# A change to a kernel

A Trainium2 kernel in raw Bass. Each change is traced through the code before it is run; then its result is given, and at the end why.

## The inputs

From the reference program:

~~~python
D_MODEL = 1024
BATCH = 1
SEQ = 512
DEPTH = 2
HEAD_DIM = 64
N_GROUP_HEADS = 4
GROUP_WIDTH = N_GROUP_HEADS * HEAD_DIM
MIX_WIDTH = 4 * GROUP_WIDTH
MLA_Q_RANK = 256
MLA_KV_RANK = 128
MLA_NOPE = 64
MLA_ROPE = 32
MLA_V = 64
SWA_KV_HEADS = 2
SWA_WINDOW = 128
IDX_HEADS = 8
IDX_DIM = 32
DSA_TOPK = 256
FOX_HEADS = 4
D_FF = 4 * D_MODEL
ROPE_THETA = 10000.0
Q_BLOCK = 128
EPS = 1e-6
IN_SPLITS = (
    MLA_Q_RANK, MLA_KV_RANK, MLA_ROPE,
    GROUP_WIDTH, SWA_KV_HEADS * HEAD_DIM, SWA_KV_HEADS * HEAD_DIM,
    GROUP_WIDTH, GROUP_WIDTH, GROUP_WIDTH, IDX_HEADS * IDX_DIM, IDX_DIM, IDX_HEADS,
    GROUP_WIDTH, GROUP_WIDTH, GROUP_WIDTH, FOX_HEADS,
)
IN_WIDTH = sum(IN_SPLITS)
DEPTH_2 = 1
DN_HEADS = 8
DN_DK = 128
DN_DV = 128
DN_QK_WIDTH = DN_HEADS * DN_DK
DN_WIDTH = DN_HEADS * DN_DV
CONV_K = 4
CHUNK = 64
DIL_CONFIGS = ((128, 1), (512, 4), (2048, 16))
HEADS_PER_GROUP = 4
ATTN_HEADS = HEADS_PER_GROUP * len(DIL_CONFIGS)
ATTN_HEAD_DIM = 64
def setup_inputs(seed=0):
    out = dict(first_inputs(seed))
    for name, value in second_inputs(seed + 1).items():
        if name != "x":
            out[name + "_2"] = value
    return out
def setup_inputs(seed=0):
    import zlib
    import numpy as np
    out = dict(_drawn_inputs(seed))
    spreads = {}
    factors = {'mla_q_norm': 8.0,
     'mla_kv_norm': 5.834,
     'swa_sinks': 8.0,
     'fox_b_f': 2.816,
     'norm_w_2': 6.739,
     'ada_b_2': 7.878,
     'a_log_2': 2.984,
     'dn_norm_w_2': 8.0,
     'final_norm_w_2': 2.79}
    for name, (base, spread) in spreads.items():
        noise = np.random.default_rng([zlib.crc32(name.encode()), seed]).standard_normal(out[name].shape)
        drawn = base * np.exp(spread * noise) if base else spread * noise
        out[name] = __import__('jax').numpy.asarray(drawn.astype(out[name].dtype))
    for name, factor in factors.items():
        out[name] = (out[name] * factor).astype(out[name].dtype)
    return out
~~~

## The kernel

This version passes the check below. Parts that the changes do not touch are left out, as marked.

~~~python
import itertools
from contextlib import ExitStack, contextmanager
import numpy as np
import concourse.bass as bass
from concourse import mybir
F32 = mybir.dt.float32
F32R = mybir.dt.float32r
BF16 = mybir.dt.bfloat16
ACT = mybir.ActivationFunctionType
ALU = mybir.AluOpType
AX_X = mybir.AxisListType.X
P = 128
S = 512
D = 1024
T = S // P
KD = D // P
DEPTH = 2
# ... lines 18 to 31 left out
VALUES_W = V_MLA + 256
def tok(name):
    return PLACE[name]
QA, KA, BQ, BK, CQ, CK, QI, KI, DQ, DK = 0, 4, 8, 10, 12, 14, 16, 18, 19, 21
# ... lines 36 to 40 left out
SPLIT_RING = 3
SLOT = 1056
PAIR_SLOT = 1088
class Chain:
    def __init__(self, eng, sem):
        self.eng, self.sem, self.n = eng, sem, 0
# ... lines 47 to 51 left out
    for _ in range(n):
        pe.matmul(bank[:, 0:P], ident_half[:], ident_half[:], start=True, stop=True)
class WeightRing:
    def __init__(self, nc, ctx):
        self.buf = ctx.enter_context(nc.sbuf_tensor("weight_ring", [P, RING, SLOT], F32))
        self.pairs = ctx.enter_context(nc.sbuf_tensor("weight_pairs", [P, SPLIT_RING, 2, PAIR_SLOT], F32R))
        self.landed = [ctx.enter_context(nc.semaphore(f"weights_landed_{i}")) for i in range(RING)]
        self.rounded = ctx.enter_context(nc.semaphore("weights_rounded"))
        self.split = ctx.enter_context(nc.semaphore("weights_split"))
# ... lines 61 to 109 left out
    def sems(self):
# ... lines 111 to 116 left out
def stage(nc, names):
    with ExitStack() as ctx:
        sems = [ctx.enter_context(nc.semaphore(n)) for n in names.split()]
        yield sems
        clear(nc, sems)
class Part:
    def __init__(self, nc, ctx):
        self.nc, self.ctx, self.block, self.made = nc, ctx, None, []
    def sems(self, prefix, names):
# ... lines 126 to 144 left out
def spread(ap, axis, n):
    ap = ap.unsqueeze(axis)
    shape = list(ap.shape)
    shape[axis] = n
    return ap.broadcast_to(shape)
Q_NORM, KV_NORM, PER_LAYER = 0, 2, 4
def opening(nc, sb, psum, weights, x, operand, small, a):
    ident = sb("ident", [P, P])
# ... lines 153 to 155 left out
    ident_half = sb("ident_half", [P, P], BF16)
# ... lines 157 to 159 left out
    sinks = sb("sinks", [P, DEPTH, 4])
# ... lines 161 to 167 left out
    with ExitStack() as ctx:
        early = ctx.enter_context(nc.sbuf_tensor("early_root", [P, 1], F32))
        window = ctx.enter_context(nc.sbuf_tensor("window", [P, 2 * P], F32))
# ... lines 171 to 174 left out
        with stage(nc, TAIL_SEMS + " filled cleared masked formed gains_landed vectors_landed others_landed "
                   "vectors_turned stored halved x_landed_0 x_landed_1 x_landed_2 x_landed_3") as sems, nc.Block() as block:
            filled, cleared, masked, formed, gains_landed, vectors_landed, others_landed, vectors_turned, stored, halved = sems[-14:-4]
# ... lines 178 to 246 left out
            def _(act):
                act.wait_ge(filled, 2)
                act.activation(early[:], eps[:], ACT.Sqrt)
                for t in range(T):
                    act.wait_ge(x_landed[t], 16)
                    norm.square(act, t)
                    norm.root(act, t)
                for t in range(T - 1):
                    norm.high(act, t)
                weights.high(act, 1 - SPLIT_RING)
                norm.high(act, T - 1)
                act.wait_ge(stored, 1)
                act.activation(silu_c[:], cols[:, 8:16], ACT.Silu)
            @block.tensor
            def _(pe):
                pe.wait_ge(masked, 1)
                pe.wait_ge(halved, 1)
                keep_busy(pe, psum[:, 7, :], ident_half, 40)
                for t in range(T):
                    norm.turn(pe, t)
                    if t < T - 1:
                        keep_busy(pe, psum[:, 7, :], ident_half, 12)
                pe.wait_ge(norm.low_rows, 2)
                pe.wait_ge(gains_landed, 16 * 2 * DEPTH)
                n = DEPTH * PER_LAYER
                pe.transpose(psum[:, 0, 0:n], gain_rows[:], ident[0:n, 0:n]).then_inc(vectors_turned, 1)
                pe.wait_ge(vectors_landed, 16 * 5)
                pe.transpose(psum[:, 1, 0:64], vec_rows[:], ident[0:64, 0:64])
                pe.transpose(psum[:, 1, 64:160], conv_rows[:], ident[0:96, 0:96]).then_inc(vectors_turned, 1)
                pe.wait_ge(norm.low_rows, 4)
                keep_busy(pe, psum[:, 2, :], ident_half, 60)
            @block.gpsimd
            def _(pool):
                own = Chain(pool, masked)
                pool.wait_ge(filled, 1)
                own(pool.affine_select(out=ident[:], in_=ident[:], compare_op=ALU.not_equal, fill=1.0, base=0,
                                       pattern=[[-1, P]], channel_multiplier=1))
                pool.wait_ge(filled, 4)
                own(pool.affine_select(out=causal[:], in_=causal[:], compare_op=ALU.is_ge, fill=MASKED, base=S - P,
                                       pattern=[[-1, S]], channel_multiplier=1))
                own(pool.affine_select(out=window[:], in_=window[:], compare_op=ALU.is_ge, fill=MASKED, base=P,
                                       pattern=[[-1, 2 * P]], channel_multiplier=1))
                own(pool.affine_select(out=window[:], in_=window[:], compare_op=ALU.is_gt, fill=MASKED, base=0,
                                       pattern=[[1, 2 * P]], channel_multiplier=-1))
    return ((ident, ones, causal, (ident_half, causal_half, window_half), gate_forms, eps),
            (gains, sinks, forget_bias), (cols, conv_cols, head_vecs, gate_row, silu_c))
TAIL_SEMS = ("gain_landed tile_done summed gated squared totalled rooted renormed squared_again rooted_again scaled turned "
             "high_rows low_rows tail_own")
class Norm:
    def __init__(self, psum, x, weights, ident, eps, small, work, operand, sems, again=None, ident_half=None):
        self.ident_half = ident_half
        self.SLOTS, self.TURNS = work.shape[1] - 1, 2
        self.psum, self.x, self.weights, self.ident, self.eps = psum, x, weights, ident, eps
        self.rows, self.gain, self.operand = work[:, 0:self.SLOTS, :], work[:, self.SLOTS, :], operand
        self.halves = [small[:, 0:4], small[:, 4:8]]
        self.total, self.root_of, self.rstd = small[:, 8:12], small[:, 12:16], small[:, 16:20]
# ... lines 303 to 397 left out
class Residual(Norm):
    def products(self, pe, start, lhs, chunks, per_half, written=None, freed=None, between=None):
        psum, weights = self.psum, self.weights
# ... lines 401 to 407 left out
        psum, weights = self.psum, self.weights
# ... lines 409 to 438 left out
    def add(self, dve, c, t, end, gate=None):
# ... lines 440 to 447 left out
        if gate is not None:
            row, buf = gate
# ... lines 450 to 452 left out
            dve.tensor_tensor(buf[:, n % 2, :], prod, row[:, cols], ALU.mult).then_inc(self.gated, 1)
# ... lines 454 to 494 left out
        if self.operand is not None:
            weights.high(act, end - SPLIT_RING + 1)
            self.high(act, T - 1)
class Job:
    def __init__(self, scores, width, mask, scale, values, sink=None, sinks=None):
# ... lines 500 to 516 stand in the diff
    def _(pe):
        def scores(p):
            pair = (2 * p, 2 * p + 1)
            if freed is not None and p < len(freed[1]):
                pe.wait_ge(freed[0], freed[1][p])
            for j in pair:
                if j >= SB:
                    pe.wait_ge(powered, j - SB + 1)
            for i in range(len(jobs[2 * p].scores)):
                for j in pair:
                    lhs, rhs = jobs[j].scores[i]
                    pe.matmul(psum[:, j % SB, 0:jobs[j].width], lhs, rhs, start=(i == 0), stop=False)
            for j in pair:
                first = jobs[j].width - jobs[j].mask.shape[1]
                pe.matmul(psum[:, j % SB, first:jobs[j].width], ident_half[:], jobs[j].mask, start=False,
# ... lines 532 to 538 stand in the diff
                    elif split_copies:
                        pe.wait_ge(copied_act, p)
                    else:
                        pe.wait_ge(copied_act, j - 1)
                for b in range(jobs[j].width // P):
                    mm = pe.transpose(psum[:, TB + j % 2, b * P:(b + 1) * P],
                                      probs[:, j % PB, b * P:(b + 1) * P], ident[:])
                mm.then_inc(turned, 1)
        def values(p):
# ... lines 548 to 578 stand in the diff
                    pe.wait_ge(sem, count_needed)
            if 0 <= p - VALUES < pairs:
                values(p - VALUES)
            if p == TURN:
                for sem, count_needed in turns_ready:
                    pe.wait_ge(sem, count_needed)
            if 0 <= p - TURN < pairs:
# ... lines 586 to 593 stand in the diff
        def largest(j):
            dve.wait_ge(scored, j + 1)
            dve.tensor_reduce(stats[:, 4, j:j + 1], psum[:, j % SB, 0:jobs[j].width], AX_X, ALU.max).then_inc(found, 1)
        def shift(j):
            job = jobs[j]
            dve.wait_ge(found, j + 1)
            if job.sink is None:
                dve.tensor_scalar(stats[:, 0, j:j + 1], stats[:, 4, j:j + 1], -job.scale, None,
                                  ALU.mult).then_inc(shifted, 1)
# ... lines 603 to 615 stand in the diff
            dve.wait_ge(turned, j + 1)
# ... lines 617 to 637 stand in the diff
            dve.tensor_tensor(low, psum[:, OUT + run % 2, :], high.bitcast(F32), ALU.subtract).then_inc(stored_low, 1)
        count, step, needed, picked = besides or (0, None, 0, None)
        n_besides = 0
        def beside(p, times):
            nonlocal n_besides
            for _ in range(times):
# ... lines 644 to 650 left out
        for p in range(pairs + STORE + 1):
            if count and p == needed:
                assert n_besides == count
                dve.wait_ge(besides_done, count)
            if p < pairs:
                largest(2 * p)
# ... lines 657 to 678 stand in the diff
            act.wait_ge(shifted, j + 1)
            if j >= PB:
                act.wait_ge(turned, j - PB + 1)
            act.activation(probs[:, j % PB, 0:job.width], psum[:, j % SB, 0:job.width], ACT.Exp,
                           bias=stats[:, 0, j:j + 1], scale=job.scale,
                           accum_out=stats[:, 1, j:j + 1]).then_inc(powered, 1)
        def copy(j):
            w = jobs[j].width
            act.wait_ge(turned, j + 1)
            if j >= 2:
# ... lines 689 to 695 stand in the diff
            if 0 <= p - TURN < pairs:
                copy(2 * (p - TURN))
                if not split_copies:
                    copy(2 * (p - TURN) + 1)
# ... lines 700 to 712 stand in the diff
        w = weights.take(pe)
        for kk in range(w[0].shape[1]):
            if written is not None:
                pe.wait_ge(written, k + 1)
            for t in range(T):
                tile = slice(t * P, (t + 1) * P)
# ... lines 719 to 723 left out
def product_by_channels(pe, psum, banks, weights, pair, chunks, written=None):
# ... lines 725 to 728 left out
        for h, bank in enumerate(banks):
# ... lines 730 to 738 left out
def rows(w, k0, kk, c0, c1):
# ... lines 740 to 745 left out
class OutputProducts:
    def __init__(self, part, prefix, psum, x, weights, ident, ident_half, eps, small, work, lhs, per_half):
        self.per_half, self.weights, self.lhs, self.psum = per_half, weights, lhs, psum
        self.block = part.block
        self.tail = Residual(psum, x, weights, ident, eps, small, work, lhs, part.sems(prefix, TAIL_SEMS),
                             ident_half=ident_half)
        self.first = self.start = None
    def first_half(self, pe, stored_low, banks_freed):
        k, self.start = 0, self.weights.taken
        for i in range(self.per_half):
            w = self.weights.take(pe)
            for kk in range(w[0].shape[1]):
                if k == 0:
                    pe.wait_ge(*banks_freed)
                pe.wait_ge(stored_low, k + 1)
# ... lines 761 to 777 left out
        def _(sp):
            weights.send(sp, start + 1)
            sp.wait_ge(*rows_read)
            tail.load_gain(sp, gain_row)
            weights.send(sp, start + 2 * per_half - 1)
            tail.gain_loaded(sp)
        @self.block.tensor
        def _(pe):
            finish_woven(self.first)
            tail.second_half(pe, self.lhs, KD, per_half)
        @self.block.scalar
        def _(act):
            tail.finish_act(act, start, per_half)
        @self.block.vector
        def _(dve):
            tail.finish_dve(dve, start, per_half)
# ... lines 794 to 805 left out
def layers(nc, psum, x, operand, weights, consts, vectors, plans, small, besides_last, a):
    ident, ones, causal, (ident_half, causal_half, window), gate_forms, eps = consts
    all_gains, all_sinks, all_forget_bias = vectors
    table_rows = nc.inline_tensor(tables(), name="position_tables")
    for l, (_, n_out, n_down) in enumerate(plans):
        lay = ExitStack()
        def sb(name, shape, ctx=lay, dtype=F32):
            return ctx.enter_context(nc.sbuf_tensor(f"{name}_{l}", shape, dtype))
        gains = all_gains[:, l * PER_LAYER:(l + 1) * PER_LAYER]
        sinks = all_sinks[:, l, :]
        forget_bias = all_forget_bias[:, l:l + 1]
        last = l == DEPTH - 1
        with part(nc) as layer:
            with ExitStack() as mix:
                values = sb("values", [P, T, VALUES_W], mix)
# ... lines 821 to 827 left out
                with ExitStack() as ctx:
                    n_selected, held, scores_ready, turns_ready, values_ready, picked = front(
                        layer, f"front_{l}", psum, weights, operand, turned, values, sb("latents", [P, T, LATENT_W], ctx), gates,
                        chosen, gains, forget_bias[:, 0:1], gate_forms, small, ident, ident_half, causal,
                        sb("position_table", [P, TABLE_W], ctx)[:], table_rows,
                        sb("latent_t", [P, 3, 2, S], ctx, F32R)[:], sb("gate_work", [P, 3, S], ctx)[:], best, select)
                mixed = operand
                with ExitStack() as ctx:
                    jobs = layer_jobs(turned, values, gates, kept, causal_half, window, sinks)
# ... lines 837 to 847 stand in the diff
                              output.fill(stored_low, (powered, n_jobs)))
                output.rest((scored, n_jobs // 4), a["norm2"][l:l + 1, :])
            besides = besides_last() if last else (None, None)
            with ExitStack() as ctx:
                hidden = sb("hidden", [P, KH, 2, S], ctx, F32R)
                work = sb("mlp_work", [P, 3, D], ctx)
                mlp(layer, f"mlp_{l}", (output.tail.low_rows, 2 * T), psum, x, weights, operand, hidden, KH, work, n_down // 2,
# ... lines 855 to 857 left out
class Modulation:
    LAG, SLOTS = 2, 3
# ... lines 860 to 874 left out
    def add(self, dve):
        i = self.n_added
        if i < self.count:
            k, part = i // 3, i % 3
            row, total = self.buf[:, i % self.SLOTS, :], self.sums[:, part, :]
# ... lines 880 to 888 left out
class UpProjection:
    B = 3
    def __init__(self, psum, weights, turned_x, hidden, n, work, start, sems, summed=None):
        self.summed = summed
        self.psum, self.weights, self.turned_x, self.hidden, self.n, self.start = psum, weights, turned_x, hidden, n, start
        flat = work[:].rearrange("p r d -> p (r d)").rearrange("p (b s) -> p b s", s=S)
        self.relu, self.square = flat[:, 0:self.B], flat[:, self.B:2 * self.B]
        self.rectified, self.squared, self.rounded, self.low = sems
# ... lines 897 to 937 left out
def mlp(part, prefix, input_ready, psum, x, weights, operand, hidden, n, work, per_half, ident, ident_half, eps, small, gain_row,
        besides=(None, None)):
# ... lines 940 to 947 left out
    sems, block = part.sems(prefix, names), part.block
# ... lines 949 to 954 left out
        _, masks = besides[0]
# ... lines 956 to 961 left out
    def _(sp):
        for f in range(n):
            weights.send(sp, start + f + 1)
            if f == 0:
                sp.wait_ge(*input_ready)
            if modulation is not None:
                modulation.send(sp)
        weights.send(sp, second)
        if modulation is not None:
            sp.dma_start(gate_row[:], gate_source.to_broadcast([P, D])).then_inc(biases_landed, 16)
        for f in range(n):
            weights.send(sp, second + f + 1)
            if modulation is not None:
                modulation.send(sp)
        weights.send(sp, down + per_half // 2)
        sp.wait_ge(low, n)
        tail.load_gain(sp, gain_row)
        if modulation is not None:
            sp.wait_ge(modulation.added, modulation.count)
            for i, row in enumerate(bias_rows):
                sp.dma_start(biases[:, i, :], row.to_broadcast([P, D])).then_inc(biases_landed, 16)
        weights.send(sp, end - 1)
        tail.gain_loaded(sp)
    if masks is not None:
        @block.gpsimd
        def _(pool):
            pool.wait_ge(*input_ready)
            masks(pool, Chain(pool, masked))
# ... lines 990 to 1020 left out
    def _(pe):
        pe.wait_ge(*input_ready)
        up_1.products(pe)
        for c in range(2):
            pe.wait_ge(rectified_1, n - 4 + 4 * c)
            product_by_tokens(pe, psum, 4 * c, weights, hidden, per_half, n, low_1)
        up.products(pe)
        tail.products(pe, down, hidden, n, per_half, low, ((rectified, n - 4), (rectified, n)), rows_between)
    @block.scalar
    def _(act):
        up_1.rectify(act)
        for i in range(first_down, second):
            weights.high(act, i)
        up.rectify(act)
        tail.finish_act(act, down, per_half)
    @block.vector
    def _(dve):
        up_1.squares(dve, modulation)
        for c in range(2):
            for i in range(per_half):
                weights.low(dve, first_down + c * per_half + i)
            dve.wait_ge(weights.items_done, first_down + (c + 1) * per_half)
            for t in range(T):
                cols = slice(c * 512, (c + 1) * 512)
                dve.tensor_tensor(x[:, t, cols], psum[:, 4 * c + t, :], x[:, t, cols], ALU.add).then_inc(summed_1, 1)
        up.squares(dve, modulation)
        dve.wait_ge(summed_1, 2 * T)
        tail.finish_dve(dve, down, per_half, None, between)
# ... lines 1049 to 1051 left out
SWAPPED = (BK, BQ, BQ + 1, CQ, CQ + 1, CK, CK + 1)
PAIR_TILES = ((KI, BK), (QI, QI + 1), (BQ, BQ + 1), (CQ, CQ + 1), (CK, CK + 1), (DQ, DQ + 1), (DK, DK + 1))
PAIR_COLS = (("ki", "ki", "ki", "ki", "bk"), ("qi",), ("bq",), ("cq_",), ("ck_",), ("dq",), ("dk",))
TOKEN_COLS = dict(A=("cv", "w"), B=("cq", "ckv", "kr", "f"), C=("bv", "dv"))
LATENT_W = 420
FRONT = ([("pair", 0), ("pair", 1)] + [("tokens", "A")] + [("pair", 2), ("pair", 3), ("pair", 4)] + [("tokens", "B")]
         + [("pair", 5), ("pair", 6), ("ukv", None), ("uq", None), ("tokens", "C")])
TABLE_W = 4 * S + P
def tables():
# ... lines 1061 to 1064 left out
    found = np.zeros((P, TABLE_W), np.float32)
# ... lines 1066 to 1094 left out
def front(part, prefix, psum, weights, operand, turned, values, lat, gates, chosen, gains, forget_bias, gate_forms, small, ident, ident_half, causal,
# ... lines 1096 to 1109 left out
    n_ring = len(SWAPPED)
# ... lines 1111 to 1125 left out
    sems, block, held = part.sems(prefix, names), part.block, {}
# ... lines 1127 to 1129 left out
     kr_permuted, kr_sined, q_permuted, q_sined, pool_own, copied_bk) = sems
# ... lines 1131 to 1164 left out
    def _(pe):
# ... lines 1166 to 1170 left out
        def dense():
            for kind, which, i, last, slot, d in steps():
# ... lines 1173 to 1181 left out
                elif kind == "tokens":
# ... lines 1183 to 1185 left out
                    per, width = w[0].shape[1], w[0].shape[2]
# ... lines 1187 to 1348 left out
    def _(dve):
        own = Chain(dve, dve_own)
# ... lines 1351 to 1432 left out
        def turn_q():
            for s in range(2):
                for hh in range(2):
                    h = 2 * s + hh
                    dve.wait_ge(q_permuted, h + 1)
                    dve.wait_ge(roped_pool, n_ring + 1 + (1 if h == 3 else 0))
                    dve.tensor_tensor(q_tmp(h), psum[64:96, 2 * ((9 + s) % 2) + hh, :], sin_32[64:96],
                                      ALU.mult).then_inc(q_sined, 1)
# ... lines 1441 to 1444 left out
    def _(pool):
        own = Chain(pool, pool_own)
        own(pool.memset(turned[0:64, KA, :], 0.0))
        pool.wait_ge(table_landed, 16)
        for r, tile in enumerate(SWAPPED):
# ... lines 1450 to 1453 left out
            if tile == BK:
                own(pool.tensor_tensor(turned[64:128, BK + 1, :], x[64:128], other[64:128], ALU.add))
                pool.tensor_tensor(x[0:64], x[0:64], other[0:64], ALU.add).then_inc(roped_pool, 1)
            else:
                pool.tensor_tensor(x, x, other, ALU.add).then_inc(roped_pool, 1)
        pool.wait_ge(tokens_stored, 2 * T)
        pool.wait_ge(squared, 2 * T)
        pool.tensor_copy(spread_f.rearrange("p t (h c) -> p t h c", h=4),
                         spread(lat[:, :, LATENT_W - 4:LATENT_W], 3, 32)).then_inc(repeated, 1)
# ... lines 1463 to 1465 left out
        for h in (1, 2, 3):
            own(pool.tensor_tensor(keys_rope(h), keys_rope(0), q_tmp(KR_TMP), ALU.add))
        pool.tensor_tensor(keys_rope(0), keys_rope(0), q_tmp(KR_TMP), ALU.add).then_inc(roped_pool, 1)
        for h in range(4):
            pool.wait_ge(q_permuted, h + 1)
# ... lines 1471 to 1478 stand in the diff
    per_tile = 2 * TOP_K // 8 + 1
    def step(dve, i):
        t, i = 1 + i // per_tile, i % per_tile
        s = chosen[:, t - 1, 0:(t + 1) * P]
        if i == per_tile - 1:
# ... lines 1484 to 1488 left out
def layer_jobs(turned, values, gates, chosen, causal, window, sinks):
    jobs = []
    for group in JOB_ORDER:
        for pair in range(2):
# ... lines 1493 to 1536 left out
GROUPS = 3
# ... lines 1538 to 1563 left out
    before, sums_of_taps, squares, soft, sigmoids, scratch = work
# ... lines 1565 to 1586 left out
        def _(sp):
            sp.dma_start(x_kept[:], x[:]).then_inc(x_stored, 16)
            weights.send(sp, end)
            sp.wait_ge(x_stored, 16)
# ... lines 1591 to 1774 left out
        def _(pool):
            pool.wait_ge(x_stored, 16)
            for c in range(2 * H):
                if c < H:
                    pool.wait_ge(evicted, c + 1)
                    src = tokens(k_tok, c)
                else:
                    pool.wait_ge(activated, c + 1)
                    src = by_token(tiles[c])
                if c >= H + NSQ:
                    pool.wait_ge(turned, c - NSQ + 1)
                elif c >= NSQ:
                    pool.wait_ge(reduced, c - NSQ + 1)
                pool.tensor_tensor(by_token(squares[c % NSQ]), src, src, ALU.mult).then_inc(squared, 1)
def woven(order, held=None, **programs):
# ... lines 1790 to 1796 left out
    for _ in program:
# ... lines 1798 to 1813 left out
def delta(nc, psum, weights, turned_x, spilled, staging, q_t, k_t, k_tok, v_tok, decay_rows, beta_t, tok_cols, last_decay,
# ... lines 1815 to 1822 left out
    READ, OUT, ADDED, DENSE, SLOTS = 3, 4, 5, 6, 3
    start = weights.taken
    pairs = n_dense // 2
# ... lines 1826 to 2225 left out
def row_gate_products(part, psum, weights, pair, pair_ready, merged, gate_ready, bank_free):
    start = weights.taken
    end = start + KD
    times_done, = part.sems("rows", "times_done")
    block = part.block
    @block.sync
    def _(sp):
        weights.send(sp, end)
    @block.tensor
    def _(pe):
        pe.wait_ge(*pair_ready)
        for c in range(0, KD, 2):
            pe.wait_ge(*bank_free[c // 2])
            product_by_channels(pe, psum, ((c + 4) % 8, (c + 5) % 8), weights, pair, KD)
    @block.scalar
    def _(act):
        for c in range(KD):
            weights.high(act, start + c + 1)
    @block.vector
    def _(dve):
        for c in range(KD):
            weights.low(dve, start + c + 1)
            dve.wait_ge(weights.items_done, start + 2 * (c // 2) + 2)
            dve.wait_ge(gate_ready, c + 1)
            dve.tensor_tensor(merged[:, c, :], psum[:, (c + 4) % 8, :], merged[:, c, :], ALU.mult).then_inc(times_done, 1)
# ... lines 2251 to 2259 left out
def second_items(w_in, w_proj_a, w_proj_b, w_out):
    one = lambda w: w.rearrange("o r c -> (o r) c")
    win, wa, wb, wout = (one(w) for w in (w_in, w_proj_a, w_proj_b, w_out))
    KB = wb.shape[0] // P
# ... lines 2264 to 2271 left out
def second_part(nc, psum, x, turned_x, weights, consts, vectors, masks, plan, small, out, a):
    ident, ones, causal, (ident_half, causal_half, window), gate_forms, eps = consts
    cols, conv_cols, head_vecs, gate_row, silu_c = vectors
    decay_mask, level_masks, window_incl_half, residues_half = masks
    _, n_conv, n_out, KB = plan
    n_conv += weights.taken
    with ExitStack() as all2:
        def sb(name, shape, ctx=all2, dtype=F32):
            return ctx.enter_context(nc.sbuf_tensor(name, shape, dtype))
# ... lines 2281 to 2299 left out
                                    (sb("before", [P, 3, S + 3], c2), sb("tap_sums", [P, 2, S], c2), [b[:, i, :] for b in (sb("squares", [P, 2, S], c2),
                                      x[:, 3, :].rearrange("p (i s) -> p i s", i=2)) for i in range(2)],
                                     sb("soft", [H, 2, S], c2), sb("sigmoids", [2 * H, S], c2)[:],
                                     (x[0:H, 0, :].rearrange("p (a s) -> p a s", a=2), x[0:H, 2, 0:4 * T], x[0:H, 1, 0:S],
                                      x[0:H, 1, S:2 * S])), n_conv, (x, x_kept))
# ... lines 2305 to 2317 left out
        with ExitStack() as ctx:
            y_pair = sb("y_pair", [P, KD, 2, S], ctx, F32R)
            q = sb("q_dilated", [P, KB, S], ctx)
            stats = sb("stats_2", [P, 5, 2 * GROUPS * 2 * T], ctx)
            y = x[:].rearrange("p t d -> p (t d)").rearrange("p (c s) -> p c s", s=S)[:, 0:KB, :]
            k = k_t[:, 0:KB, :]
            v = q_t.rearrange("p c s -> p (c s)")[:, 0:T * KB * P].rearrange("p (t c) -> p t c", t=T)
            with part(nc) as merge:
                stored, v_stored, low, gate_ready = projected_and_gated(
                    merge, psum, weights, turned_x, v_tok, q_t, y_pair, merged, k_t.rearrange("p c s -> p (c s)"), spilled, cols,
                    ident, sb("o_stats", [P, 4, T * H], ctx), y, q, k, v, KB)
# ... lines 2329 to 2335 stand in the diff
                        merge, scores_done, powers_done, psum, weights, turned_x, q_t, k, spilled[2 * H:2 * H + KB], y, y_pair,
                        stats, sb("lse", [4, GROUPS, S], c2), sb("top", [4, 2, S], c2), sb("pair", [4, 2, P], c2), ident, KB)
                merged_and_last_products(
                    merge, gate_stored, banks_weighed, y_low, z_weighted, psum, weights, y_pair, KB, q_t, merged, turned_x, x,
                    x_kept, ident, eps, small, qk[:].rearrange("p n s -> p (n s)")[:, D:6 * D].rearrange("p (r d) -> p r d", d=D),
                    n_out // 2, a["final_norm_w_2"].rearrange("(o d) -> o d", o=1), gate_row, qk[:, 0:2, :], out)
PROJECT_ORDER = ("dense dense gated dense gated dense gated dense gated dense gated dense gated dense gated dense gated dense gated "
                 "dense gated dense dense dense dense dense gated dense dense dense").split()
def projected_and_gated(part, psum, weights, operand, o_tok, z, y_pair, gate_a, junk, spilled, cols, ident, o_stats, v_t, q, k, v, C):
    base = weights.taken
    pairs = 3 * C // 2
    N_STATS = T * H
    order = PROJECT_ORDER
    found = [(dst[:, c, :], c // 2) for dst in (v_t, q, k) for c in range(C)]
    def by_head(ap):
        return ap.rearrange("p (h c) -> p h c", h=H)
    (z_landed, gate_landed, stored, o_squared, o_mean, o_root, o_own, o_scaled, z_ready, turned, gated, high, low, v_turned,
     v_stored, gate_ready) = part.sems("heads", "z_landed gate_landed stored o_squared o_mean o_root o_own o_scaled z_ready "
                                       "turned gated high low v_turned v_stored gate_ready")
    block = part.block
    @block.sync
    def _(sp):
        sp.dma_start(z, spilled[0:H].rearrange("c p s -> p c s")).then_inc(z_landed, 16)
        def dense():
            for d in range(2 * pairs):
                weights.send(sp, base + d + 1)
                if d == 12:
                    sp.wait_ge(turned, H)
                    sp.dma_start(gate_a, spilled[H:2 * H].rearrange("c p s -> p c s")).then_inc(gate_landed, 16)
                yield
        woven(order, dense=dense())
    @block.tensor
    def _(pe):
        def dense():
            for p in range(pairs):
                if p >= 2:
                    pe.wait_ge(stored, 2 * (p - 1))
# ... lines 2373 to 2409 left out
    def _(act):
# ... lines 2411 to 2423 left out
        def gated_steps():
# ... lines 2425 to 2445 left out
            for c in range(C):
# ... lines 2447 to 2449 left out
                act.activation(v[:, :, c * P:(c + 1) * P], psum[:, 4 + c % 4, :].rearrange("p (t c) -> p t c", t=T),
                               ACT.Copy).then_inc(v_stored, 1)
# ... lines 2452 to 2458 left out
    def _(dve):
        own = Chain(dve, o_own)
# ... lines 2461 to 2464 left out
        def gated_steps():
# ... lines 2466 to 2472 left out
            for t in range(T):
                o = by_head(o_tok[:, t, :])
                dve.tensor_tensor(o, o, spread(o_stats[:, 3, t * H:(t + 1) * H], 2, P), ALU.mult).then_inc(o_scaled, 1)
            yield
            for half in range(2):
# ... lines 2478 to 2483 left out
                for h in range(4 * half, 4 * half + 4):
                    dve.wait_ge(high, h + 1)
                    dve.tensor_tensor(y_pair[:, h, 1, :], z[:, h, :], y_pair[:, h, 0, :].bitcast(F32),
                                      ALU.subtract).then_inc(low, 1)
# ... lines 2488 to 2490 left out
def dilated_attention(part, ready, freed, psum, q, k, v, y, stats, C, window_incl, causal, residues, ident, ident_half, sb):
    jobs = []
    for g in range(GROUPS):
        for pair in range(2):
            for b, i in itertools.product(range(T), (2 * pair, 2 * pair + 1)):
# ... lines 2496 to 2499 left out
                keys = slice(blocks[0] * P, (b + 1) * P)
                mask = (window_incl[:, 2 * P - w:2 * P], causal[:], residues[:])[g]
                jobs.append(Job([(q[r:r + 64, c, b * P:(b + 1) * P], k[r:r + 64, c, keys])], w, mask, 64 ** -0.5,
                                [v[:, kb, c * P + r:c * P + r + 64] for kb in blocks]))
    stores = [(permuted(y[:, c, :], c // 2), lambda bank, g=c // 2: in_order(bank, g), None)
# ... lines 2505 to 2512 stand in the diff
def gate_and_merge_weights(part, scores_done, powers_done, psum, weights, operand, gate_b, z, spilled_z, y, y_pair, stats, lse, top, pair, ident, C):
    base = weights.taken
    order = GATE_ORDER
    (z_landed, stored, logged, z_ready, weighted, turned, dve_own, summed_lse, powered, spread_done, weighed, high,
     low) = part.sems("merge", "z_landed stored logged z_ready weighted turned dve_own summed_lse powered spread_done "
                      "weighed high low")
    block = part.block
    @block.sync
    def _(sp):
        sp.wait_ge(*scores_done)
        sp.dma_start(z, spilled_z.rearrange("c p s -> p c s")).then_inc(z_landed, 16)
        weights.send(sp, base + KD)
        sp.wait_ge(z_landed, 16)
    @block.tensor
    def _(pe):
        def dense():
            for p in range(KD // 2):
                if p == 0:
                    pe.wait_ge(*powers_done)
                if p >= 2:
                    pe.wait_ge(stored, 2 * (p - 1))
# ... lines 2534 to 2542 left out
        def merge():
# ... lines 2544 to 2571 left out
    def _(act):
# ... lines 2573 to 2582 left out
        def merge():
# ... lines 2584 to 2601 left out
    def _(dve):
        own = Chain(dve, dve_own)
# ... lines 2604 to 2607 left out
        def merge():
# ... lines 2609 to 2649 left out
    def _(pool):
        for c in range(C):
            pool.wait_ge(z_ready, c + 1)
            pool.tensor_tensor(y[:, c, :], y[:, c, :], z[:, c, :], ALU.mult).then_inc(weighted, 1)
    return stored, weighed, low, weighted
def merged_and_last_products(part, gate_stored, banks_weighed, y_low, z_weighted, psum, weights, y_pair, C, gate_b, merged, operand, x, x_kept, ident, eps, small, work, per_half,
# ... lines 2656 to 2658 left out
    sems = part.sems("last", TAIL_SEMS + " x_landed gate_taken merged_done high low out_landed")
    block = part.block
# ... lines 2661 to 2663 left out
    def _(sp):
        weights.send(sp, start + 1)
        sp.wait_ge(y_low, C)
        sp.dma_start(x[:], x_kept[:]).then_inc(x_landed, 16)
        weights.send(sp, last)
        sp.wait_ge(z_weighted, C)
        tail.load_gain(sp, gain_row)
        weights.send(sp, last + 2 * per_half)
        for t in range(T):
            sp.wait_ge(tail.scaled, t + 1)
            sp.dma_start(out[0, t * P:(t + 1) * P, :], tail.rows[:, t % T, :]).then_inc(out_landed, 16)
        sp.wait_ge(out_landed, 16 * T)
    @block.tensor
    def _(pe):
        for c in range(0, KD, 2):
            if c < 4:
                pe.wait_ge(gate_stored, 6 + c)
            else:
                pe.wait_ge(banks_weighed, C)
            product_by_channels(pe, psum, (c, c + 1), weights, y_pair, C, y_low if c == 0 else None)
        tail.products(pe, last, operand, KD, per_half, low, ((gate_taken, T), (gate_taken, KD)))
    @block.scalar
    def _(act):
        def round_merged(c):
            act.wait_ge(merged_done, c + 1)
            act.activation(operand[:, c, 0, :], merged[:, c, :], ACT.Copy).then_inc(high, 1)
        for c in range(KD):
            weights.high(act, start + c)
            if c >= 2:
                round_merged(c - 2)
        round_merged(KD - 2)
        round_merged(KD - 1)
        tail.finish_act(act, last, per_half)
    @block.vector
    def _(dve):
        def rest(c):
            dve.wait_ge(high, c + 1)
            dve.tensor_tensor(operand[:, c, 1, :], merged[:, c, :], operand[:, c, 0, :].bitcast(F32),
                              ALU.subtract).then_inc(low, 1)
        for c in range(KD):
            weights.low(dve, start + c)
            dve.wait_ge(weights.items_done, start + 2 * (c // 2) + 2)
            dve.tensor_tensor(gate_b[:, c, :], psum[:, c, :], gate_b[:, c, :], ALU.mult).then_inc(gate_taken, 1)
            dve.wait_ge(gate_taken, c + 1)
            dve.tensor_tensor(merged[:, c, :], merged[:, c, :], gate_b[:, c, :], ALU.add).then_inc(merged_done, 1)
            if c:
                rest(c - 1)
        rest(KD - 1)
        dve.wait_ge(low, KD)
        dve.wait_ge(x_landed, 16)
        tail.finish_dve(dve, last, per_half, (gate_row, products))
def program(nc, a, out):
    with ExitStack() as ctx:
        def sb(name, shape, dtype=F32, ctx=ctx):
            return ctx.enter_context(nc.sbuf_tensor(name, shape, dtype))
        psum = ctx.enter_context(nc.psum_tensor("psum", [P, 8, 512], F32))
# ... lines 2720 to 2760 left out
~~~

## The check

Each version is built for the chip and then run in the instruction-level simulator with its race detector on. The run must end, and the outputs must be finite and agree with the reference within bounds. A version can fail by a data race, a semaphore race, a deadlock, NaN or inf, wrong values, a read of memory that it has not written, or a refusal by the build. The simulator fills memory that was never written with NaN and refuses most reads of bytes that still belong to an earlier tile. The race detector takes semaphore waits and drains, with what follows from them, as order. Queue order serves between TensorE's matmuls and transposes, except in the row-tile case below; on another engine it does not order a compute instruction's write after an earlier compute instruction's read, whatever the distance. It also counts as data races, when nothing orders them, two engines on one PSUM bank and 32-partition quadrant, reads included; two matmuls from different row tiles of one tiling mode into one bank and quadrant; and two Pool instructions in which different Q7 cores both read or both write the same 16 partitions, the cores being counted from each operand's start partition. A wait on an engine's compute instruction covers its earlier compute instructions. Most reads of SBUF or PSUM bytes last written under another tensor's name are refused, padding included.

## Change 1, to the kernel above

~~~diff
--- before.py
+++ after.py
@@ -500,17 +500,17 @@
         self.scores, self.width, self.mask, self.scale = scores, width, mask, scale
         self.values, self.sink, self.sinks = values, sink, sinks
 RUN = 8
-TURN, VALUES, SINKS, FINISH, FLIP, STORE = 2, 3, 4, 7, 8, 9
-def attention(block, psum, jobs, stores, ident, ident_half, probs, probs_t, o_rows, stats, sems, besides=None, ready=(),
+HOLD, TURN, VALUES, STORE = 1, 3, 4, 8
+def attention(block, psum, jobs, stores, ident, ident_half, probs, probs_t, stats, sems, besides=None, ready={},
               freed=None, turns_ready=(), values_ready=(), held=None, fill=None):
-    (scored, found, shifted, powered, turned, copied_act, copied_dve, valued, normed, flipped, stored, stored_low,
+    (scored, found, shifted, powered, inverted, normed, normed_dve, turned, copied_act, copied_dve, valued, stored, stored_low,
      dve_own, besides_done, sink_shifted, sink_powered) = sems
     in_pairs = stores[0][2] is not None
     split_copies = besides is None
     n, pairs, runs = len(jobs), len(jobs) // 2, len(jobs) // RUN
     SB, PB = 4, probs.shape[1]
     TB, OUT = 4, 6
-    with_sinks = [r for r in range(runs) if jobs[RUN * r].sinks is not None]
+    with_sinks = [p for p in range(pairs) if jobs[2 * p].sinks is not None]
     def at_run(p, lag):
         return (p - lag) // 4 if p >= lag and (p - lag) % 4 == 0 and (p - lag) // 4 < runs else None
     @block.tensor
@@ -532,7 +532,7 @@
                           stop=True).then_inc(scored, 1)
         def turn(p):
             for j in (2 * p, 2 * p + 1):
-                pe.wait_ge(powered, j + 1)
+                pe.wait_ge(normed_dve if j % 2 else normed, p + 1)
                 if p:
                     if split_copies and j % 2:
                         pe.wait_ge(copied_dve, p)
@@ -548,31 +548,26 @@
             run = 2 * p // RUN
             if run >= 2 and 2 * p % RUN == 0:
                 pe.wait_ge(stored_low if in_pairs else stored, run - 1)
-            for j in (2 * p, 2 * p + 1):
-                if split_copies and j % 2:
-                    pe.wait_ge(copied_dve, p + 1)
-                elif split_copies:
-                    pe.wait_ge(copied_act, p + 1)
-                else:
-                    pe.wait_ge(copied_act, j + 1)
-                col = 64 * (j % RUN)
-                nb = len(jobs[j].values)
-                for b, v in enumerate(jobs[j].values):
-                    mm = pe.matmul(psum[:, OUT + run % 2, col:col + 64], probs_t[:, j % 2, b * P:(b + 1) * P], v,
-                                   start=(b == 0), stop=(b == nb - 1))
-                mm.then_inc(valued, 1)
-        def flip(run):
-            pe.wait_ge(normed, run + 1)
-            for t in range(T):
-                mm = pe.transpose(psum[:, OUT + run % 2, t * P:(t + 1) * P], o_rows[:, run % 2, t * P:(t + 1) * P],
-                                  ident[:])
-            mm.then_inc(flipped, 1)
-        for sem, count_needed in ready:
-            pe.wait_ge(sem, count_needed)
+            pair = (2 * p, 2 * p + 1)
+            if split_copies:
+                pe.wait_ge(copied_act, p + 1)
+                pe.wait_ge(copied_dve, p + 1)
+            else:
+                pe.wait_ge(copied_act, 2 * p + 2)
+            tile = slice(P * (p % T), P * (p % T + 1))
+            nb = len(jobs[2 * p].values)
+            for b in range(nb):
+                for h, j in enumerate(pair):
+                    mm = pe.matmul(psum[64 * h:64 * h + 64, OUT + run % 2, tile], jobs[j].values[b],
+                                   probs_t[:, j % 2, b * P:(b + 1) * P], start=(b == 0), stop=(b == nb - 1))
+                    if b == nb - 1:
+                        mm.then_inc(valued, 1)
         for p in range(pairs + STORE + 1):
+            for sem, count_needed in ready.get(p, ()):
+                pe.wait_ge(sem, count_needed)
             if p < pairs:
                 scores(p)
-            if p == TURN - 1 and held is not None:
+            if p == HOLD and held is not None:
                 finish_woven(held["pe"])
             if p == VALUES:
                 for sem, count_needed in values_ready:
@@ -586,8 +581,6 @@
                 turn(p - TURN)
             if fill is not None and p in (pairs + TURN - 1, pairs + VALUES - 1):
                 fill(pe)
-            if at_run(p, FLIP) is not None:
-                flip(at_run(p, FLIP))
     @block.vector
     def _(dve):
         own = Chain(dve, dve_own)
@@ -603,13 +596,10 @@
             else:
                 dve.scalar_tensor_tensor(out=stats[:, 0, j:j + 1], in0=stats[:, 4, j:j + 1], scalar=-job.scale,
                                          in1=job.sink, op0=ALU.mult, op1=ALU.min).then_inc(shifted, 1)
-        def shift_sinks(run):
-            js = slice(RUN * run, RUN * (run + 1))
-            def by_pair(ap):
-                return ap.rearrange("p (t h) -> p t h", h=2)
-            dve.wait_ge(shifted, RUN * (run + 1))
-            dve.tensor_tensor(by_pair(stats[:, 3, js]), by_pair(stats[:, 0, js]), spread(jobs[RUN * run].sinks, 1, T),
-                              ALU.subtract).then_inc(sink_shifted, 1)
+        def shift_sinks(p):
+            js = slice(2 * p, 2 * p + 2)
+            dve.wait_ge(shifted, 2 * p + 2)
+            dve.tensor_tensor(stats[:, 3, js], stats[:, 0, js], jobs[2 * p].sinks, ALU.subtract).then_inc(sink_shifted, 1)
         def copy(p):
             j = 2 * p + 1
             w = jobs[j].width
@@ -617,21 +607,19 @@
             if p:
                 dve.wait_ge(valued, j - 1)
             dve.tensor_copy(probs_t[:, 1, 0:w], psum[:, TB + 1, 0:w]).then_inc(copied_dve, 1)
-        def finish(run):
-            js = slice(RUN * run, RUN * (run + 1))
-            dve.wait_ge(valued, RUN * (run + 1))
+        def invert(p):
+            js = slice(2 * p, 2 * p + 2)
+            dve.wait_ge(powered, 2 * p + 2)
             total = stats[:, 1, js]
-            if run in with_sinks:
-                dve.wait_ge(sink_powered, with_sinks.index(run) + 1)
+            if p in with_sinks:
+                dve.wait_ge(sink_powered, with_sinks.index(p) + 1)
                 own(dve.tensor_tensor(stats[:, 4, js], total, stats[:, 3, js], ALU.add))
                 total = stats[:, 4, js]
-            own(dve.reciprocal(stats[:, 2, js], total))
-            if run >= 2:
-                dve.wait_ge(flipped, run - 1)
-            def by_job(ap):
-                return ap.rearrange("p (j c) -> p j c", j=RUN)
-            dve.tensor_tensor(by_job(o_rows[:, run % 2, :]), by_job(psum[:, OUT + run % 2, :]),
-                              spread(stats[:, 2, js], 2, 64), ALU.mult).then_inc(normed, 1)
+            dve.reciprocal(stats[:, 2, js], total).then_inc(inverted, 1)
+            j = 2 * p + 1
+            row = probs[:, j % PB, 0:jobs[j].width]
+            dve.wait_ge(inverted, p + 1)
+            dve.tensor_scalar(row, row, stats[:, 2, j:j + 1], None, ALU.mult).then_inc(normed_dve, 1)
         def store_low(run):
             dve.wait_ge(stored, run + 1)
             high, _, low = stores[run]
@@ -657,22 +645,22 @@
                 largest(2 * p + 1)
                 shift(2 * p)
                 shift(2 * p + 1)
+                if p in with_sinks:
+                    shift_sinks(p)
                 beside(p, 6)
-            if p == TURN - 1 and held is not None:
+            if 0 <= p - 1 < pairs:
+                invert(p - 1)
+            if p == HOLD and held is not None:
                 finish_woven(held["dve"])
-            if at_run(p, SINKS) in with_sinks:
-                shift_sinks(at_run(p, SINKS))
             if split_copies and 0 <= p - TURN < pairs:
                 copy(p - TURN)
-            if at_run(p, FINISH) is not None:
-                finish(at_run(p, FINISH))
             if in_pairs and at_run(p, STORE) is not None:
                 store_low(at_run(p, STORE))
     @block.scalar
     def _(act):
-        def power_sinks(run):
-            js = slice(RUN * run, RUN * (run + 1))
-            act.wait_ge(sink_shifted, with_sinks.index(run) + 1)
+        def power_sinks(p):
+            js = slice(2 * p, 2 * p + 2)
+            act.wait_ge(sink_shifted, with_sinks.index(p) + 1)
             act.activation(stats[:, 3, js], stats[:, 3, js], ACT.Exp).then_inc(sink_powered, 1)
         def power(j):
             job = jobs[j]
@@ -689,7 +677,7 @@
                 act.wait_ge(valued, j - 1)
             act.activation(probs_t[:, j % 2, 0:w], psum[:, TB + j % 2, 0:w], ACT.Copy).then_inc(copied_act, 1)
         def store(run):
-            act.wait_ge(flipped, run + 1)
+            act.wait_ge(valued, RUN * (run + 1))
             out, bank_view, _ = stores[run]
             act.activation(out, bank_view(psum[:, OUT + run % 2, :]), ACT.Copy).then_inc(stored, 1)
         for p in range(pairs + STORE + 1):
@@ -700,13 +688,19 @@
             if p < pairs:
                 power(2 * p)
                 power(2 * p + 1)
-            if p == TURN - 1 and held is not None:
+                if p in with_sinks:
+                    power_sinks(p)
+            if p == HOLD and held is not None:
                 finish_woven(held["act"])
-            if at_run(p, SINKS) in with_sinks:
-                power_sinks(at_run(p, SINKS))
             if at_run(p, STORE) is not None:
                 store(at_run(p, STORE))
-ATTENTION_SEMS = ("scored found shifted powered turned copied_act copied_dve valued normed flipped stored stored_low "
+    @block.gpsimd
+    def _(pool):
+        for j in range(0, n, 2):
+            pool.wait_ge(inverted, j // 2 + 1)
+            rows = probs[:, j % PB, 0:jobs[j].width]
+            pool.tensor_scalar(rows, rows, stats[:, 2, j:j + 1], None, ALU.mult).then_inc(normed, 1)
+ATTENTION_SEMS = ("scored found shifted powered inverted normed normed_dve turned copied_act copied_dve valued stored stored_low "
                   "dve_own besides_done sink_shifted sink_powered")
 def product_by_tokens(pe, psum, bank, weights, lhs, n_items, chunks, written=None, k=0):
     for i in range(n_items):
@@ -837,11 +831,12 @@
                     n_jobs = len(jobs)
                     stores = [(mixed[:, c, 0, :], lambda bank: bank, mixed[:, c, 1, :]) for c in range(KD)]
                     sems = layer.sems(f"mix_{l}", ATTENTION_SEMS)
-                    scored, powered, stored_low = sems[0], sems[3], sems[11]
+                    scored, powered, stored_low = sems[0], sems[3], sems[12]
                     output = OutputProducts(layer, f"out_{l}", psum, x, weights, ident, ident_half, eps, small,
                                             flat_turned[:, 0:3 * D].rearrange("p (r d) -> p r d", d=D), operand, n_out // 2)
-                    attention(layer.block, psum, jobs, stores, ident, ident_half, sb("probs", [P, 6, S], ctx),
-                              sb("probs_t", [P, 2, S], ctx), sb("o_rows", [P, 2, S], ctx),
+                    probs_t = sb("probs_t", [P, 2, S], ctx)
+                    sb("kept_free", [P, T * LATENT_W + TABLE_W - 2 * S], ctx)
+                    attention(layer.block, psum, jobs, stores, ident, ident_half, sb("probs", [P, 8, S], ctx), probs_t,
                               sb("stats", [P, 5, n_jobs], ctx), sems,
                               (select[0] - n_selected, lambda dve, i: select[1](dve, n_selected + i), 3 * n_jobs // 8, picked),
                               scores_ready, None, turns_ready, values_ready, held,
@@ -1471,8 +1466,9 @@
             own(pool.tensor_tensor(query_rope(h), query_rope(h), cos_32[64:96], ALU.mult))
             pool.wait_ge(q_sined, h + 1)
             pool.tensor_tensor(query_rope(h), query_rope(h), q_tmp(h), ALU.add).then_inc(roped_pool, 1)
-    scores_ready = ((raw_stored, 2 * len(PAIR_TILES) + 8), (q_sined, 4), (roped_pool, n_ring + 1 + 4), (copied_bk, 32))
-    turns_ready = ((tokens_stored, 2 * T + T // 2),)
+    scores_ready = {0: ((raw_stored, 2 * len(PAIR_TILES) + 8), (q_sined, 2), (roped_pool, n_ring + 1 + 2), (copied_bk, 32)),
+                    T: ((q_sined, 4),)}
+    turns_ready = ((roped_pool, n_ring + 1 + 4), (tokens_stored, 2 * T + T // 2))
     values_ready = ((stored_dve, T - T // 2), (values_stored, 2))
     return n_selected, held, scores_ready, turns_ready, values_ready, (selected, n_selected)
 def select_keys(chosen, kept, best):
@@ -2329,7 +2325,7 @@
                 times_done = row_gate_products(merge, psum, weights, y_pair, (low, H), merged, gate_ready,
                                                ((v_stored, KB), (v_stored, KB), (stored, 3 * KB), (stored, 3 * KB)))
                 scores_done, powers_done = dilated_attention(
-                    merge, ((stored, 3 * KB), (v_stored, KB)), (times_done, (KD - 2, KD)), psum, q, k, v, y, stats, KB,
+                    merge, {0: ((stored, 3 * KB), (v_stored, KB))}, (times_done, (KD - 2, KD)), psum, q, k, v, y, stats, KB,
                     window_incl_half, causal_half, residues_half, ident, ident_half, sb)
                 with ExitStack() as c2:
                     gate_stored, banks_weighed, y_low, z_weighted = gate_and_merge_weights(
@@ -2505,8 +2501,8 @@
               for c in range(C)]
     sems = part.sems("dilated", ATTENTION_SEMS)
     with ExitStack() as c2:
-        attention(part.block, psum, jobs, stores, ident, ident_half, sb("probs2", [P, 6, 2 * P], c2),
-                  sb("probs_t2", [P, 2, 2 * P], c2), sb("o_rows2", [P, 2, S], c2), stats, sems, None, ready, freed)
+        attention(part.block, psum, jobs, stores, ident, ident_half, sb("probs2", [P, 8, 2 * P], c2),
+                  sb("probs_t2", [P, 2, 2 * P], c2), stats, sems, None, ready, freed)
     scored, powered = sems[0], sems[3]
     return (scored, len(jobs)), (powered, len(jobs))
 GATE_ORDER = "dense merge dense merge dense merge dense merge dense merge dense merge dense merge dense".split()
~~~

### Trace

1. Hunks in order.
   - Constants: HOLD=1, TURN=3, VALUES=4, STORE=8. `o_rows`, `flipped` and `flip` go. `inverted` and `normed_dve` are added, and `with_sinks` counts pairs.
   - PE `turn`: waits on `normed`/`normed_dve`.
   - PE `values`: writes [64,128] outputs at partitions 0 and 64 of bank OUT+run%2. `ready` becomes a dict keyed by p.
   - DVE: `shift_sinks(p)`, and `invert(p)`, which also scales the odd row.
   - ACT: `power_sinks(p)`; `store` waits on `valued`.
   - Pool: new program that scales the even rows.
   - `layers`: `stored_low` is sems[12]; order is probs_t, `kept_free`, probs (8 slots), stats.
   - `front`: `scores_ready` needs only q_sined 2 and roped_pool n_ring+3 at p=0, and q_sined 4 at p=T. `turns_ready` gains roped_pool n_ring+5.
   - Dilated call: a dict for `ready`, probs2 with 8 slots, no o_rows2.

2. Semaphore names. ATTENTION_SEMS reads scored 0, found 1, shifted 2, powered 3, inverted 4, normed 5, normed_dve 6, turned 7, copied_act 8, copied_dve 9, valued 10, stored 11, stored_low 12. The unpack in `attention` has the same order. sems[3] is still `powered` and sems[12] is `stored_low`. This closes.

3. Do the new products give the right layout? The old path put job j at column 64*(j%8) and flipped each 128 columns. Pair t therefore became [two heads' channels, tokens of tile t]. The new one writes values.T @ probs_t, [64 channels, 128 queries], at partition 64h and columns 128*(p%4). The result is the same. Both heads' groups are open at once in one bank, h=0 in quadrants 0-1 and h=1 in quadrants 2-3. By the Trainium skill's PSUM page a start clears only the bank × the quadrants written, so neither clears the other. Earlier tiles are complete when a later start clears their bits, and the data stays. Both are K=128, so there are no different row tiles.

4. Is there a cycle in the loop? Middle trip p=10.
   - PE scores(10) waits powered 17 and 18 (pair 8, ACT trip 8).
   - values(6) waits copies of pair 6, made in trip 9.
   - turn(7) waits normed 8 and normed_dve 8. DVE `invert(7)` runs in trip 8 and needs powered 16 from ACT trip 7.
   - ACT power(20) waits turned 13, which PE trip 9 gives.
   - DVE copy(7) waits valued 14, pair 6, issued before turn(7) on PE.

   First trips: invert(0) at p=1, turn(0) at p=3, values(0) at p=4. Last trips: run r is valued by trip 4r+7 and stored at 4r+8. The last run falls at pairs+4, inside `pairs + STORE + 1`. No cycle.

5. Rows of probs. ACT writes slot j%8. DVE waits powered 2p+2 and releases `inverted`. Pool scales even rows and DVE scales odd rows after its own wait on `inverted`. PE waits on both before transposing. ACT's rewrite waits turned j-7, which covers job j-8 and, through PE's waits, Pool and DVE. Pool's operands are SBUF with a [P,1] scalar, which is legal. Closed.

6. Sinks. `shift_sinks(p)` waits shifted 2p+2. The old `spread(..., 1, T)` implies sinks of [P,2], which matches `stats[:, 0, js]`. The add into `stats[:, 4, js]` follows the read in `shift` through shifted, powered and the DVE wait. Whether every job of a run carries `sinks` stands in left-out lines.

7. Memory in `layers`. Front: latents 6720 B, table 8704 B, latent_t 12288 B, gate_work 6144 B. Now probs_t takes 4096 B and kept_free (1680+2176-1024)*4 = 11328 B, which ends at 15424, the start of latent_t. probs takes 16384 B over latent_t and gate_work slots 0 and 1. stats begins in gate_work slot 2. The end is below the front's total, so space closes. Does the weakened `ready` leave scratch in use? `q_tmp` for heads 2 and 3 may still be read by Pool during p=0..3. If it lies in gate_work, stats and probs overwrite it; if in latents, probs_t is covered by the roped_pool wait at TURN. Its definition is left out, so this stays open.

8. PSUM against the weakened `scores_ready`. What else did q_sined 4 protect? `turn_q` reads `psum[64:96, 2 * ((9 + s) % 2) + hh, :]`.
   - s=0: 9%2=1, so h=0 reads bank 2 and h=1 reads bank 3.
   - s=1: 10%2=0, so h=2 reads bank 0 and h=3 reads bank 1.

   The increments q_sined 1 to 4 follow in that order. At p=0 PE now waits only for q_sined 2, which covers banks 2 and 3. scores(0) then writes `psum[:, j % SB, ...]` with j=0 and 1, banks 0 and 1, all 128 partitions. These are the banks DVE still has to read for heads 2 and 3.

9. Does another wait close it? roped_pool n_ring+1+2 says Pool finished head 1, which needs q_sined 2 only. `copied_bk` 32 and raw_stored 22 carry other names than the sine products; their increments are left out, yet neither is printed as following q_sined 4. scores(0) skips the `powered` wait since j<4, and `freed` is None here. The (q_sined, 4) wait now stands at p=4, after banks 0 and 1 have been written at p=0 and again at p=2. DVE's `largest(0)` comes later on DVE's queue and holds back nothing on PE before scores(0). scores(2) waits powered 1, which through `largest` might come after turn_q, but that is too late for scores(0).

10. Could PE have waited inside left-out lines of the front before reaching attention? A bank reuse there might wait q_sined 4, but the last step, tokens C, looks to be what `held` finishes at p=1, after scores(0). The original list carried q_sined 4 explicitly at this spot. On printed lines, DVE's read of bank 0, quadrant 2 and PE's matmul there are unordered. The skill's PSUM page says such a pair in one bank and quadrant collides, and a value overwritten before h=2 is read would be wrong too.

11. Dilated part. probs2 8192 B plus probs_t2 2048 B is less than before. Its `ready` keeps all waits at p=0. ACT's last store waits valued 48, which covers Pool and PE reads before later tensors lie there. Closed as far as printed.

12. Ranking. The first fault met is in layer 0: scores(0) into banks 0 and 1 against DVE's `turn_q` reads for heads 2 and 3, unordered once q_sined 4 became 2. The scratch overlay of step 7 is a second possible race. Everything in the new normalisation path closes. The forecast is a data race, with some doubt left by the unprinted front lines.

Verdict before the run: it fails with a data race (chance of passing: 21 in 100).

### Result

The version failed with a data race.

~~~text
PsumBankConflict: PSUM bank conflict (core 0): PE WRITE(psum) and the earlier DVE READ(psum) both use PSUM bank 0, partitions 64-95, and nothing orders them: the earlier instruction is DVE instruction #187 and engine PE is only synchronized with DVE instructions through #177.
Prior Instruction I-1873 : DVE TensorTensor wait:S[front_0_roped_pool]>=8 out=[dt.float32@latents_0_set+108544:[[1680, 32], [1, 512]]] in=[dt.float32@psum_set+262144:[[4096, 32], [1, 512]], dt.float32@position_table_0_set+140800:[[2176, 32], [1, 512]]] op=AluOpType.mult  update:S[front_0_q_sined]++1
Current Instruction I-1976 :  PE Matmult wait:S[front_0_copied_bk]>=32 out=[dt.float32@psum_set:[[4096, 128], [1, 128]]] in=[dt.float32@turned_qk_0_set+2048:[[11776, 96], [1, 128]], dt.float32@turned_qk_0_set:[[11776, 96], [1, 128]]] start_tensor_calc=True stop_tensor_calc=False tile_size=(128, 128) tile_position=(0, 0) 
~~~

## Trying a fix

Steps 8 and 9 found it. DVE #187 reads bank 0, partitions 64-95, for head 2. PE, synchronized only through #177, writes bank 0 after `q_sined` 2. Banks 0 and 1 need `q_sined` 4 at p=0; waiting at p=T is too late.

~~~diff
--- before.py
+++ after.py
@@ -1467,6 +1467,5 @@
             pool.wait_ge(q_sined, h + 1)
             pool.tensor_tensor(query_rope(h), query_rope(h), q_tmp(h), ALU.add).then_inc(roped_pool, 1)
-    scores_ready = {0: ((raw_stored, 2 * len(PAIR_TILES) + 8), (q_sined, 2), (roped_pool, n_ring + 1 + 2), (copied_bk, 32)),
-                    T: ((q_sined, 4),)}
+    scores_ready = {0: ((raw_stored, 2 * len(PAIR_TILES) + 8), (q_sined, 4), (roped_pool, n_ring + 1 + 2), (copied_bk, 32))}
     turns_ready = ((roped_pool, n_ring + 1 + 4), (tokens_stored, 2 * T + T // 2))
     values_ready = ((stored_dve, T - T // 2), (values_stored, 2))
~~~

With `q_sined` at 4 before scores(0), both remaining sine reads of banks 0 and 1 are ordered before PE's writes. The earlier `roped_pool` count stays, and its full count still precedes scores(T). No cycle is added, since the kernel before the change waited for 4 here. The message places the head 2 scratch in latents, under `probs_t` and `kept_free`, which eases step 7. Late gate_work users in unprinted lines could still race with probs or stats. Chance of passing: 77 in 100.

The patched version failed with a data race.

~~~text
RaceCondition: Serialization hazard (Pool instruction with Q7 core 0 reading SBUF partitions 64-79 then Pool instruction with Q7 core 4 reading SBUF partitions 64-79): the earlier instruction is Pool instruction #47 and engine Pool is only synchronized with Pool instructions through #46 when the current instruction issues; two Q7 cores both reading, or both writing, the same 16 SBUF partitions at the same time can corrupt data and hang the Pool engine (seen on trn2 hardware). Make the Pool engine wait for the earlier instruction's completion before it issues the current one.
Earlier instruction:
I-1969 :  PL TensorTensor wait:S[front_0_q_sined]>=4 out=[dt.float32@turned_qk_0_set+755200:[[11776, 32], [1, 512]]] in=[dt.float32@turned_qk_0_set+755200:[[11776, 32], [1, 512]], dt.float32@latents_0_set+107520:[[1680, 32], [1, 512]]] op=AluOpType.add  update:S[front_0_roped_pool]++1
[cut]
~~~

### A second try, on top of the first

The bank conflict is gone, and a second fault that it hid now shows. Pool #47 adds 32 rows from partition 64, waits for `q_sined` 4 and increments `roped_pool`: it is the head 3 add that ends the front's Pool program. Counted from its start, its core 0 reads partitions 64-79. The current instruction is cut from the message. It is likely the first `pool.tensor_scalar(rows, rows, ...)` of change 1, on rows from partition 0, where core 4 reads 64-79. Its wait on `inverted` leads back through `powered` and PE's p=0 waits to `roped_pool` n_ring+1+2 only, so Pool is covered through #46. Pool has to wait for count n_ring+1+4 first, which is `turns_ready[0]`. Raising PE's count instead would delay its scores; the dilated call's empty `turns_ready` adds no wait.

~~~diff
--- before.py
+++ after.py
@@ -697,4 +697,6 @@
     @block.gpsimd
     def _(pool):
+        for sem, count_needed in turns_ready[:1]:
+            pool.wait_ge(sem, count_needed)
         for j in range(0, n, 2):
             pool.wait_ge(inverted, j // 2 + 1)
~~~

The new wait makes #47 and all earlier Pool instructions complete before the first row scaling. It waits only for increments of Pool's own earlier front program, so it adds no cycle, and the later scalings all start at partition 0 with the same core split. Layer 1 uses the same lines. What remains is an unprinted late user of gate_work, or another Pool instruction with a shifted start in a later part. Chance of passing: 80 in 100.

The patched version passed the check.

The run confirms both waits together; the Pool hunk was not run alone, and nothing was run on a chip. The second message cuts off the current instruction; that it is a row scaling from partition 0 is inferred from the core numbers, and the pass with a wait placed just ahead of those scalings bears it out. The patch cures both faults and gives up scores(0) overlapping the sine products of heads 2 and 3. "Under `probs_t` and `kept_free`" is false: column 1024 lies past `probs_t`. "Covered through #46" is not from n_ring+1+2, which reaches head 1's add, #43; #46 is head 3's product, likely awaited by `own`.

## Why change 1 failed

The rule that decides the first fault is that two engines on one PSUM bank and 32-partition quadrant must be ordered, reads included. It stands in the check and in the Trainium skill's PSUM page. Before the change, `(q_sined, 4)` stood ahead of all scores. By that page an overlap on the chip raises a collision error and can spoil the read. If the matmul came wholly first, head 2 would read scores. Whether a chip meets the fault depends on timing.

The second fault has its own rule: two Pool instructions in which different Q7 cores both read, or both write, the same 16 partitions need a wait or an explicit drain between them, the cores being counted from each operand's start partition. Queue order is no such wait, and the hazard is real on trn2. Before the change `attention` had no Pool program. The change gave it one, but put the wait for the last `roped_pool` count on PE at trip TURN only, which does not hold back Pool's first row scalings.

The trace in hindsight. Step 8 decided the first fault, with step 9 ruling out the other waits. The second fault was missed: step 5 called Pool's row scaling closed after checking its operands and its order against ACT, DVE and PE, and step 12 repeated that for the whole path. Neither compared it with the front's Pool instructions that start at partition 64.

Step 7 left the place of `q_tmp` open. The first message puts head 2's buffer in latents at column 1024 (108544 − 64 × 1680), past the 1024 columns of `probs_t`, so under `kept_free`, which no printed line writes. The second message puts head 3's buffer at column 0 (107520 = 64 × 1680), under `probs_t`, whose first write follows PE's wait for `roped_pool` n_ring + 5 at TURN. Neither buffer lies in gate_work, so the race on scratch suspected there is ruled out for both.

Step 10 guessed at left-out front lines; the first message, with PE synchronized only through DVE #177 against #187, settles that no wait there helps. Step 6 left the sinks of a run to unprinted lines.

To carry over. When a change lowers a wait count so that a new phase starts earlier, list which PSUM bank and quadrants each increment's instruction reads or writes, in loop order, and compare those above the new count with what the new phase touches before a later wait covers them. When it gives Pool a new program, compare the start partitions with those of the Pool instructions before it, and, where different cores would both read or both write the same 16 partitions, look for an explicit drain or a wait in the Pool program that leads back to the earlier instruction.
